# A change to a kernel

A Trainium2 kernel in raw Bass. Each change is traced through the code before it is run; then its result is given, and at the end why.

## The inputs

From the reference program:

~~~python
D_MODEL = 1024
BATCH = 1
SEQ = 256
DEPTH = 2
DEC_BATCH = 8
DEC_SEQ = 4
PAST_LEN = 2048
PAGE_SIZE = 128
N_EVEN = (DEPTH + 1) // 2
N_ODD = DEPTH // 2
H_A = 4
DK_A = D_MODEL // 16
DV_A = D_MODEL // 8
GK_RANK = 16
GATE_NORM = 16.0
GLA_CHUNK = 16
POOL_WINDOWS = (2, 4, 8, 16)
POOL_CH = D_MODEL // 2
POOL_GROUP = POOL_CH // len(POOL_WINDOWS)
POOL_BUF = max(POOL_WINDOWS) - 1
IN_A = 2 * H_A * DK_A + 2 * H_A * DV_A + GK_RANK + POOL_CH
MIX_A = H_A * DV_A + POOL_CH
H_C = 4
DK_C = D_MODEL // H_C
DV_C = 2 * DK_C
RET_CHUNK = 64
IN_C = 2 * H_C * DK_C + 2 * H_C * DV_C
MIX_C = H_C * DV_C
N_EXPERTS = 64
N_GROUPS = 8
TOPK_GROUPS = 4
TOP_K = 8
D_EXPERT = D_MODEL // 4
D_SHARED = D_MODEL // 4
ROUTED_SCALE = 2.5
P_DIM = 256
ALPHA = (2.0 * DEPTH) ** 0.25
BETA = (8.0 * DEPTH) ** -0.25
NORM_EPS = 1e-5
kernel_name = 'gla_pool_retnet_moe_deepnorm_step'
F32 = jnp.float32
~~~

The reference program's inputs, by name, type and shape:

~~~text
x_prompt: float32 [1, 256, 1024]
x_sample: float32 [8, 4, 1024]
state_gla: float32 [1, 8, 4, 64, 128]
state_pool: float32 [1, 8, 15, 512]
state_ret: float32 [1, 8, 4, 256, 512]
p_prompt: float32 [2, 1, 256, 256]
p_sample: float32 [2, 8, 4, 256]
w_in_a: float32 [1, 1024, 2064]
w_gk2: float32 [1, 16, 256]
b_gk: float32 [1, 256]
g_norm_a: float32 [1, 128]
w_pool: float32 [1, 4, 128, 128]
b_pool: float32 [1, 4, 128]
pool_scale: float32 [1, 512]
w_out_a: float32 [1, 1024, 1024]
w_in_c: float32 [1, 1024, 6144]
w_out_c: float32 [1, 2048, 1024]
ln1_g: float32 [2, 1024]
ln1_b: float32 [2, 1024]
ln2_g: float32 [2, 1024]
ln2_b: float32 [2, 1024]
w_router: float32 [2, 1024, 64]
router_bias: float32 [2, 64]
w_exp_gate: float32 [2, 64, 1024, 256]
w_exp_up: float32 [2, 64, 1024, 256]
w_exp_down: float32 [2, 64, 256, 1024]
w_sh_gate: float32 [2, 1024, 256]
w_sh_up: float32 [2, 1024, 256]
w_sh_down: float32 [2, 256, 1024]
w_ple_gate: float32 [2, 1024, 1024]
w_ple_proj: float32 [2, 256, 1024]
~~~

## The kernel

This version passes the check below. Parts that the changes do not touch are left out, as marked.

~~~python
from contextlib import ExitStack
import numpy as np
import concourse.bass as bass
from concourse import mybir
F32 = mybir.dt.float32
F32R = mybir.dt.float32r
U32 = mybir.dt.uint32
I32 = mybir.dt.int32
ALU = mybir.AluOpType
ACT = mybir.ActivationFunctionType
AX = mybir.AxisListType
P = 128
D = 1024
# ... lines 14 to 17 left out
TS = NSEQ * DSEQ
T = SEQ + TS
CH = [(0, 128), (128, 128), (256, TS)]
ORD = (2, 0, 1)
KC = D // P
DEPTH = 2
H = 4
# ... lines 25 to 33 left out
E = 64
# ... lines 35 to 42 left out
BLK = 64
PAIRS = E // 2
MOE_PANELS = 3 * PAIRS - 1
SLOTS = 6
PW = 4096
# ... lines 48 to 54 stand in the diff
        self.ap, self.size, self.at = ap, size, 0
    def take(self, n):
        a = self.ap[:, self.at:self.at + n]
        self.at += n
        assert self.at <= self.size, (self.at, self.size)
        return a
def constants():
# ... lines 62 to 88 left out
    ds = np.zeros((P, H, TS))
# ... lines 90 to 122 left out
def group_order():
    g = []
    def xt(tag, chunks):
        g.extend((tag, j, q) for j in chunks for q in range(2))
    def out(tag, chunks=range(3)):
        g.extend((tag, j, n) for j in chunks for n in range(2))
# ... lines 129 to 131 left out
    for l in range(DEPTH):
# ... lines 133 to 150 left out
        else:
            for kind, h, i in odd_schedule():
# ... lines 153 to 164 left out
                elif kind == "norm":
                    g.append(("rms", h, i))
                elif kind in ("out", "fold"):
                    g.append((f"out{l}", "fold" if kind == "fold" else h, i))
                else:
                    g.append((kind, h, i))
        if l % 2 == 0:
            out(f"out{l}")
# ... lines 173 to 179 stand in the diff
        out(f"pw{l}", ORD)
        g.extend((f"fold{l}", n) for n in range(2))
        for j in ORD:
            xt(f"xTc{l}", (j,))
            out(f"pg{l}", (j,))
    return g
ODD_GROUPS = ("qkh", "vv", "vstrips", "gg", "ratt", "kT", "kTs", "roT", "roTs", "sn", "sp", "rms", "out1")
def plan_groups():
    at, used, nxt, banks = {}, [0] * 8, 0, 8
    for name in group_order():
# ... lines 190 to 196 stand in the diff
        else:
            banks = 7 if name[0] in ODD_GROUPS else 8
            b = nxt % banks
            nxt += 1
        at[name] = (b, used[b])
        used[b] += 1
# ... lines 203 to 218 left out
def trunk(nc, A, O, C):
    GRP = plan_groups()
    PANELS = plan_panels()
    NUM, n = {}, 0
    for name, _ in PANELS:
# ... lines 224 to 233 left out
    with ExitStack() as ctx:
# ... lines 235 to 237 left out
        def sem(*name):
            key = "_".join(map(str, name))
            if key not in names:
                names[key] = ctx.enter_context(nc.semaphore(key))
            return names[key]
        W = sb("weights", SLOTS * PW)
        Xb = sb("x_tok", 3 * D)
        XTb = sb("x_feat", KC * T)
        LNb = sb("ln_rows", 2 * D)
        CC = sb("const", C[0].shape[1])
        SIDE = sb("side", 2048)
        SMb = sb("small", 480)
        ASZ = 16830
        AR = sb("arena", ASZ)
# ... lines 252 to 257 stand in the diff
        cc = Cut(CC[:, :], C[0].shape[1])
        ident, tri = cc.take(P), cc.take(P)
        iota = cc.take(BLK * 5)
        slotc = cc.take(3)
# ... lines 262 to 269 left out
        rbias = sm.take(E)
# ... lines 271 to 273 left out
        colmax, flagf = sm.take(1), sm.take(1)
        flagi = sm.take(1).bitcast(I32)
# ... lines 276 to 344 left out
        SC, SEL, MK, MR, MSK, CUM = (a.take(3 * E).rearrange("p (j e) -> p j e", j=3) for _ in range(6))
        G8 = a.take(24 * 8).rearrange("p (g k) -> p g k", g=24)
        GS, RK = a.take(24), a.take(24)
        GT8, GE8 = (a.take(192) for _ in range(2))
# ... lines 349 to 359 stand in the diff
        HH = [a.take(DE) for _ in range(2)]
        HT = [a.take(2 * P).rearrange("p (c t) -> p c t", c=2) for _ in range(2)]
        YS = [SIDE[:, D * i:D * i + D] for i in range(2)]
        XGT = [XTb[:, D * i:D * i + D].rearrange("p (c t) -> p c t", c=KC) for i in range(2)]
        a = Cut(AR[:, mark:], ASZ - mark)
        YK = [a.take(TOPK * w).rearrange("p (k n) -> p k n", k=TOPK) for w in (YW, D - YW)]
        YS4 = XTb[:, 0:2 * D].rearrange("p (k n) -> p k n", k=2)
# ... lines 367 to 371 left out
        bank_full = [sem("bank_full", b) for b in range(8)]
        bank_free = [sem("bank_emptied", b) for b in range(8)]
        slot_full = [sem("panel_landed", s) for s in range(SLOTS)]
        phase_end = sem("phase_end")
        def bank(name):
            return PS[:, GRP[name][0], :]
# ... lines 378 to 386 left out
        def full(eng, name):
            b, u = GRP[name]
            eng.wait_ge(bank_full[b], u + 1)
        def emptied(eng, name):
            b, u = GRP[name]
            eng.wait_ge(bank_free[b], u + 1)
# ... lines 393 to 395 left out
        class Steps:
# ... lines 397 to 403 left out
            def run(self, ins):
                ins.then_inc(self.sem, 1)
                self.n += 1
                self.last = (self.sem, self.n)
            def free(self, ins, name):
                b, u = GRP[name]
                ins.then_inc(bank_free[b], 1)
                self.last = (bank_free[b], u + 1)
# ... lines 412 to 418 left out
            def tell(self, ins, s):
                k = self.counts.get(id(s), 0) + 1
                self.counts[id(s)] = k
                ins.then_inc(s, 1)
                self.last = (s, k)
            def phase(self):
                self.phases += 1
                self.after.nop().then_inc(phase_end, 1)
# ... lines 427 to 439 left out
        def tokens(eng, dst, src, s):
            pr, sa = src
            eng.dma_start(dst[:, 0:2, :], pr.rearrange("(j p) n -> p j n", p=P)).then_inc(s, 16)
            eng.dma_start(dst[0:TS, 2, :], sa).then_inc(s, 16)
# ... lines 444 to 447 left out
        def norm_rows(eng, l, k):
            for i, nm in enumerate((f"ln{k}_g", f"ln{k}_b")):
                eng.dma_start(norm_place(l, k)[i], A[nm][l:l + 1, :].broadcast_to([P, D])).then_inc(sem("ln_in", l, k), 16)
        @block.sync
        def _(sp):
            def wait_slot(num):
                if num >= SLOTS:
                    g = LAST[num - SLOTS]
                    if g[0].startswith("moe"):
                        sp.wait_ge(bank_full[g[2]], GRP[(g[0],)][g[2]] + g[1] + 1)
# ... lines 458 to 479 left out
            tokens(sp, X, (A["x_prompt"][0], A["x_sample"].rearrange("b s d -> (b s) d")), sem("x_in"))
            for l in range(DEPTH):
                if l % 2 == 0:
# ... lines 483 to 485 left out
                    sp.dma_start(wglr, wi.rearrange("(p c) n -> p c n", c=KC)[:, :, GCOL:GCOL + RANK]).then_inc(g, 16)
                    sp.dma_start(wgk2[0:RANK, :], A["w_gk2"][0]).then_inc(g, 16)
                    sp.dma_start(bgk, A["b_gk"][0].rearrange("(f p) -> p f", p=P), allow_slow_non_contiguous=True).then_inc(g, 16)
                    panel(("qk",), split_cols(wi, 0))
                    sp.dma_start(CE, C[1]).then_inc(sem("even_table"), 16)
                    sp.dma_start(spl[0:NSEQ * PBUF, :], A["state_pool"][0].rearrange("b t c -> (b t) c")).then_inc(sem("old_inputs"), 16)
                    panel(("v",), split_cols(wi, VCOL))
                    sp.dma_start(gnorm, A["g_norm_a"][0].rearrange("(p o) -> p o", o=1), allow_slow_non_contiguous=True).then_inc(s, 16)
                    sp.dma_start(bpool, A["b_pool"][0].rearrange("g p -> p g"), allow_slow_non_contiguous=True).then_inc(s, 16)
                    sp.dma_start(pscale, A["pool_scale"][0].rearrange("(g p) -> p g", p=P), allow_slow_non_contiguous=True).then_inc(s, 16)
                    sp.dma_start(wpool.rearrange("p (g n) -> p g n", g=4), A["w_pool"][0].rearrange("g c d -> c g d")).then_inc(s, 16)
                    panel(("u",), split_cols(wi, UCOL))
                    for f in range(2):
                        for r in range(2):
                            sp.dma_start(gs0[64 * r:64 * r + 64, f, :, :],
                                         A["state_gla"][0][:, 2 * f + r].rearrange("b k v -> k b v")).then_inc(s, 16)
# ... lines 502 to 517 left out
                base = GRP[(f"moe{l}",)]
                def expert_panel(num, e0, k, dst=None, s=None):
# ... lines 520 to 525 left out
                    for q, (w, e) in enumerate(halves):
                        if isinstance(e, int):
                            src = w[l, e:e + 1]
                        else:
                            src = w[l, bass.ds(e, 1)]
                        c = KC if k < 2 else 2
                        sp.dma_start(dst[:, 2048 * q:2048 * q + 2048],
                                     src.rearrange("o (p c) n -> (o p) (c n)", c=c)).then_inc(s, 16)
                for pr in range(2):
# ... lines 535 to 543 stand in the diff
                def two_pairs(it):
                    for u in range(2):
                        for k in range(3):
                            if isinstance(it, int) and u == 1 and k == 2:
                                continue
                            b = 5 if k == 2 else 2
                            sp.wait_ge(bank_full[b], base[b] + u - 1 + 2 * it)
                            expert_panel(n0 + 3 * u + k, 4 * it + 2 * u, k)
                with sp.Fori(1, PAIRS // 2 - 1) as it:
                    two_pairs(it)
                two_pairs(PAIRS // 2 - 1)
                tp = lambda w: w.rearrange("(f p) n -> p f n", p=P)
                panel((f"dp{l}",), two(tp(A["w_sh_down"][l]), tp(A["w_ple_proj"][l]),
                                       lambda x: x.rearrange("p (f n) -> p f n", f=2)))
                for n in range(2):
# ... lines 559 to 565 stand in the diff
                    with sp.Fori(0, 4) as m:
                        with sp.Fori(0, PAIRS) as pr:
                            sp.wait_ge(sem("ov_y", l), m * PAIRS + pr + 1)
                            for k in range(3):
# ... lines 570 to 576 left out
                    sp.wait_ge(sem("ov_y", l), 4 * PAIRS + 1)
# ... lines 578 to 811 left out
        def _(pe):
            st = Steps(pe, None)
            order = iter(group_order())
            def begin(name):
                assert next(order) == name, name
                b, u = GRP[name]
                if u:
                    pe.wait_ge(bank_free[b], u)
                return PS[:, b, :]
            def end(ins, name):
                b, u = GRP[name]
                ins.then_inc(bank_full[b], 1)
                st.last = (bank_full[b], u + 1)
            def transpose_x(tag, j, ready=None):
# ... lines 826 to 828 left out
                xc = X[0:r, j, :].rearrange("p (m c) -> p c m", c=KC)
# ... lines 830 to 869 left out
            for l in range(DEPTH):
# ... lines 871 to 883 left out
                            tok((f"out{l}", j, n), lambda c: MTE[:, c, o:o + r], lambda c: w[:, c, :], r, 8)
                    fold(f"out{l}")
                st.phase()
# ... lines 887 to 893 stand in the diff
                    for c in range(KC):
                        last = pe.matmul(ps[0:r, E * j:E * j + E], XT[:, c, o:o + r], wr[:, c, :],
                                         start=(c == 0), stop=(c == KC - 1))
                end(last, (f"router{l}",))
                landed(pe, (f"shgu{l}",))
                sg = wp(NUM[(f"shgu{l}",)]).rearrange("p (m c n) -> p m c n", m=2, c=KC)
                def shared(f):
# ... lines 901 to 913 stand in the diff
                        pe.matmul(ps[0:r, E * j:E * j + E], ones[:, 0:r], MSK[:, jj, :], start=(jj == 0), stop=False)
                    last = pe.matmul(ps[0:r, E * j:E * j + E], tri[0:r, 0:r], MSK[0:r, j, :], start=(j == 0), stop=True)
                for f in range(2):
# ... lines 917 to 923 stand in the diff
                n0 = NUM[(f"moe{l}",)]
# ... lines 925 to 932 stand in the diff
                    for c in range(4):
                        for j, (o, r) in enumerate(CH):
# ... lines 935 to 940 stand in the diff
                        for s in range(2):
                            rhs = w[s].rearrange("p (m c n) -> p m c n", m=2, c=KC)[:, :, c, :]
                            last = pe.matmul(ps[64 * s:64 * s + 64, :], XGT[u][:, c, 64 * s:64 * s + 64], rhs,
                                             start=(c == 0), stop=(c == KC - 1))
                    return last
                def turn_hidden(u, ps):
                    hc = HH[u].rearrange("p (m c) -> p c m", c=2)
                    for c in range(2):
                        last = pe.transpose(ps[:, c * P:c * P + P], hc[:, c, :], ident)
                    return last
                def down(u, n, w, ps):
                    wd = w.rearrange("p (s c n) -> p s c n", s=2, c=2)
                    for c in range(2):
                        for s in range(2):
# ... lines 955 to 964 stand in the diff
                for b in range(7):
                    pe.wait_ge(bank_free[b], base[b])
                def two_pairs(it):
# ... lines 968 to 976 stand in the diff
                            n = n0 + 3 * u + k
# ... lines 978 to 985 stand in the diff
                        pe.wait_ge(bank_free[3], base[3] + pr + 1)
                        if isinstance(it, int) and u == 1:
                            wd = LASTW
                            pe.wait_ge(sem("last_down_in"), 32 * (l + 1))
                        else:
                            n = n0 + 3 * u + 2
                            wd = wp(n)
                            pe.wait_ge(slot_full[n % SLOTS], 32 * (n // SLOTS + 1) + 32 * it)
                        for h in range(2):
                            pe.wait_ge(bank_free[4 + h], base[4 + h] + pr)
                            down(u, h, wd, PS[:, 4 + h, :]).then_inc(bank_full[4 + h], 1)
# ... lines 997 to 1008 stand in the diff
                            pe.wait_ge(sem("ov_onehot", l), s + 1)
                            meta(0, pr, PS[:, 6, :]).then_inc(sem("ov_meta", l), 1)
                            rows(0, 0, PS[:, 0, :])
                            rows(0, 1, PS[:, 1, :]).then_inc(sem("ov_rows", l), 1)
                            pe.wait_ge(sem("ov_xgt", l), s + 1)
                            pe.wait_ge(sem("ov_w", l), 96 * s + 96)
                            gate_up(0, last_panels[0:2], PS[:, 2, :]).then_inc(sem("ov_gu", l), 1)
                            pe.wait_ge(sem("ov_hidden", l), s + 1)
                            turn_hidden(0, PS[:, 3, :]).then_inc(sem("ov_hT", l), 1)
                            pe.wait_ge(sem("ov_hTc", l), s + 1)
                            down(0, 0, last_panels[2], PS[:, 4, :])
                            down(0, 1, last_panels[2], PS[:, 5, :]).then_inc(sem("ov_y", l), 1)
                    pe.wait_ge(sem("ov_yc", l), 4 * PAIRS)
# ... lines 1022 to 1051 left out
        def _(act):
# ... lines 1053 to 1061 left out
            def norm_root(l, k, i, j):
                act.wait_ge(sem("variance", l, k), i + 1)
                st.tell(act.activation(rstd[:, j:j + 1], bnag[:, 2 * j + 1:2 * j + 2], ACT.Sqrt, bias=eps), sem("std", l, k))
# ... lines 1065 to 1069 left out
            for l in range(DEPTH):
# ... lines 1071 to 1073 left out
                if l % 2 == 0:
# ... lines 1075 to 1078 left out
                    st.tell(st.after.activation(LB, LB, ACT.Ln, bias=ones[:, 0:1]), sem("log_term"))
                    act.wait_ge(sem("summed"), 1)
                    st.tell(act.activation(EB, LB, ACT.Exp, scale=1.0 / 16), sem("decays"))
                    st.tell(act.activation(EN, LB, ACT.Exp, scale=-1.0 / 16), sem("decays"))
                    act.wait_ge(sem("to_end"), 1)
                    st.tell(act.activation(KDF, KDF, ACT.Exp, scale=1.0 / 16), sem("decays"))
# ... lines 1085 to 1108 left out
                    for name, hs, ts in ((("oT", 0), slice(0, 2), slice(0, SEQ)), (("oT", 1), slice(2, 4), slice(0, SEQ)),
# ... lines 1110 to 1113 left out
                        st.tell(act.activation(SQE[:, hs, ts], ps, ACT.Square), sem("sq"))
# ... lines 1115 to 1125 left out
                else:
                    def one_sequence(h, b):
# ... lines 1128 to 1131 left out
                        st.tell(copy(KDB[b % 2], KH, scale=own_k[:, b:b + 1]), sem("sequence_keys"))
                    act.wait_ge(sem("odd_in"), 16)
                    for kind, h, i in odd_schedule():
# ... lines 1135 to 1165 left out
                        elif kind == "outp":
                            for g in range(2):
# ... lines 1168 to 1171 left out
                                st.tell(act.activation(RSQ[:, 2 * g:2 * g + 2, 0:SEQ], ps, ACT.Square), sem("squares", 0))
                                st.free(copy(ROT[:, 2 * g:2 * g + 2, 0:SEQ], ps), ("roT", h, g))
                        elif kind == "outs":
# ... lines 1175 to 1178 left out
                            st.tell(act.activation(RSQ[:, :, SEQ:T], ps, ACT.Square), sem("squares", 1))
# ... lines 1180 to 1189 left out
                            norm_root(l, 1, h, h)
                if l % 2 == 0:
                    for j in range(3):
                        if j == 2:
# ... lines 1194 to 1204 stand in the diff
                def shared(f):
                    full(act, (f"sh{l}", f))
                    st.free(act.activation(HSf[:, f, :], bank((f"sh{l}", f))[:, 0:T], ACT.Silu), (f"sh{l}", f))
                for f in range(2):
                    shared(f)
                full(act, (f"pT{l}",))
# ... lines 1211 to 1216 left out
                base = GRP[(f"moe{l}",)]
                def rows(u, q, ps):
                    return copy(XGT[u][:, 4 * q:4 * q + 4, :], ps.rearrange("p (c t) -> p c t", c=4))
                for q in range(2):
                    full(act, (f"rows{l}", q))
                    st.free(rows(0, q, bank((f"rows{l}", q))), (f"rows{l}", q))
                def two_pairs(it):
                    for u in range(2):
# ... lines 1225 to 1243 stand in the diff
                        with act.Fori(0, PAIRS) as pr:
                            s = m * PAIRS + pr
                            act.wait_ge(sem("ov_rows", l), s + 1)
                            rows(0, 0, PS[:, 0, :])
                            rows(0, 1, PS[:, 1, :]).then_inc(sem("ov_xgt", l), 1)
                            act.wait_ge(sem("ov_gu", l), s + 1)
                            act.activation(HS[0], PS[:, 2, 0:DE], ACT.Silu).then_inc(sem("ov_silu", l), 1)
                            act.wait_ge(sem("ov_hT", l), s + 1)
                            copy(HT[0], PS[:, 3, 0:256].rearrange("p (c t) -> p c t", c=2)).then_inc(sem("ov_hTc", l), 1)
# ... lines 1253 to 1280 left out
        def even_dve(dve, st, TT, TSc, STT):
# ... lines 1282 to 1286 left out
            st.tell(STT(LB, LX, -1.0, LX, ALU.mult, ALU.max), sem("gate_logits"))
# ... lines 1288 to 1293 left out
            for f in range(2):
                st.after
                ins = dve.tensor_tensor_scan(LB[:, f, :], keep, LX[:, f, :], 0.0, ALU.mult, ALU.add)
                if f:
                    st.tell(ins, sem("summed"))
# ... lines 1299 to 1301 left out
            for f in range(2):
                for k, (o, n, c) in enumerate(((0, SEQ, CA), (SEQ, TS, DSEQ))):
# ... lines 1304 to 1306 left out
                    if f and k:
                        st.tell(ins, sem("to_end"))
# ... lines 1309 to 1351 left out
            st.after.nop().then_inc(sem("states"), 1)
# ... lines 1353 to 1382 left out
            for j, (o, r) in enumerate(CH):
# ... lines 1384 to 1389 left out
                st.tell(TT(mix, mix, att, ALU.mult), sem("mixed"))
        def odd_dve(dve, st, TT, TSc, STT, norm, residual):
            gam = [1.0 - 2.0 ** (-5.0 - h) for h in range(H)]
            dve.wait_ge(sem("odd_in"), 16)
            for kind, h, i in odd_schedule():
                if kind == "qkh" and i % 2:
# ... lines 1396 to 1410 left out
                    st.tell(TT(RQ[:, 2 * m + 1, :], RT[:, 0, :], RT[:, 1, :], ALU.add), sem("roped"))
                elif kind == "scores":
                    st.after
                    for e in range(2):
                        ins = dve.tensor_copy(KS4[:, e], RQ[:, 2 + e, SEQ:T].unsqueeze(1).broadcast_to([P, 4, TS]))
                        if e:
                            st.tell(ins, sem("sample_keys"))
# ... lines 1418 to 1428 left out
                    for e in range(2):
                        ins = TT(QM[:, e], RT[:, e, 0:TS].unsqueeze(1).broadcast_to([P, NSEQ, TS]), own_q, ALU.mult)
                        if e:
                            st.tell(ins, sem("sample_queries"))
# ... lines 1433 to 1441 left out
                    st.tell(TT(KH[64:128, :], KSC[64:128, :], KH[64:128, :], ALU.subtract), sem("keys_split"))
# ... lines 1443 to 1447 left out
                    st.tell(TT(V4[96:128, :], v[96:128, :], V4[96:128, :], ALU.subtract), sem("values_split"))
# ... lines 1449 to 1464 left out
                elif kind == "fold" or kind == "out" and h < 2:
                    residual(1, h, i)
                    if i:
                        norm(1, 1, h, h, sem("x_mid", 1))
        def experts_dve(dve, st, TT, TSc, STT, l, x_half, norm):
            R3 = [P, 3, E]
            x_half(f"xTb{l}", range(3))
            st.run(dve.memset(MSK, 0.0))
            st.run(dve.memset(POS, -1.0))
# ... lines 1474 to 1481 stand in the diff
            for g in range(24):
                st.run(dve.max(G8[:, g, :], sel8[:, g, :]))
            st.after
            st.run(TT(GS, G8[:, :, 0], G8[:, :, 1], ALU.add))
# ... lines 1486 to 1508 left out
            st.after
            for j in range(3):
                st.run(dve.match_replace(MR[:, j, :], T8[:, j, :], MK[:, j, :], -2 * BIG))
# ... lines 1512 to 1518 stand in the diff
            st.after
            st.run(TSc(DEN, DEN, 1e-20, None, ALU.add))
            st.after
            st.run(dve.reciprocal(DEN, DEN))
            st.after
            for j in range(3):
                st.run(TSc(TAB[:, j, 0:E, 1], MR[:, j, :], DEN[:, j:j + 1], ROUTED, ALU.mult, ALU.mult))
            for j in range(3):
                st.run(dve.tensor_tensor_scan(SEL[:, j, :], ones[:, 0:E], MSK[:, j, :], 0.0, ALU.mult, ALU.add))
# ... lines 1528 to 1533 stand in the diff
                st.free(TT(HSf[:, f, :], HSf[:, f, :], bank((f"sh{l}", 2 + f))[:, 0:T], ALU.mult), (f"sh{l}", 2 + f))
            shared(0)
            full(dve, (f"cum{l}",))
            ps = bank((f"cum{l}",))
            st.run(STT(CUM[:, 0:2, :], ps[:, 0:2 * E].rearrange("p (j e) -> p j e", j=2), 1.0, MSK[:, 0:2, :], ALU.add, ALU.mult))
            st.run(STT(CUM[0:TS, 2, :], ps[0:TS, 2 * E:3 * E], 1.0, MSK[0:TS, 2, :], ALU.add, ALU.mult))
            st.free(dve.tensor_copy(PT[:, :, SEQ:T], ps[:, 256:256 + 2 * TS].rearrange("p (f t) -> p f t", f=2)), (f"cum{l}",))
            st.after
# ... lines 1542 to 1548 stand in the diff
                for j in range(3):
                    last = TT(OH[u][:, j], it_.unsqueeze(1).broadcast_to([P, 2, BLK]),
# ... lines 1551 to 1563 stand in the diff
            st.after
            onehot(0, 0, 0).then_inc(sem("onehot", l), 1)
# ... lines 1566 to 1601 stand in the diff
                dve.wait_ge(sem("scattered", l, 1), 16 * (PAIRS // 2))
                with dve.Fori(0, 4) as m:
                    with dve.Fori(0, PAIRS) as pr:
                        s = m * PAIRS + pr
                        onehot(0, pr, m * BLK + BLK).then_inc(sem("ov_onehot", l), 1)
                        dve.wait_ge(sem("ov_meta", l), s + 1)
                        meta(0, PS[:, 6, :]).then_inc(sem("ov_metac", l), 1)
# ... lines 1609 to 1611 left out
                        slot_rows(0).then_inc(sem("ov_lists", l), 1)
# ... lines 1613 to 1617 left out
                        dve.tensor_copy(YS[0][:, 512:1024], PS[:, 5, :]).then_inc(sem("ov_yc", l), 1)
# ... lines 1619 to 1628 left out
            def summed(i):
                j = ORD[i]
                r = CH[j][1]
                if i == 0:
                    dve.wait_ge(sem("y_samples"), 32 * (l + 1))
                    st.tell(TT(YS4[:, 0, :], YS4[:, 0, :], YS4[:, 1, :], ALU.add), sem("y_samples_summed"))
# ... lines 1635 to 1649 left out
            def gate(i):
                j = ORD[i]
                r = CH[j][1]
                for n in range(2):
# ... lines 1654 to 1658 left out
                    st.tell(TT(x, x, SG[n][0:r, :], ALU.add), sem("gated", l))
                st.after
                st.tell(dve.nop(), sem("x_out", l))
# ... lines 1662 to 1668 left out
        def _(dve):
            st = Steps(dve, sem("dve_steps"))
            TT, TSc, STT = dve.tensor_tensor, dve.tensor_scalar, dve.scalar_tensor_tensor
# ... lines 1672 to 1682 left out
            def norm(l, k, i, j, done, half=None):
# ... lines 1684 to 1690 left out
                st.tell(dve.bn_aggr(bnag[0:r, 2 * j:2 * j + 2], bnst[0:r, :]), sem("variance", l, k))
# ... lines 1692 to 1704 left out
            for l in range(DEPTH):
# ... lines 1706 to 1710 left out
                if l % 2 == 0:
                    for j in range(3):
                        for n in range(2):
                            residual(l, j, n)
                        norm(l, 1, j, j, sem("x_mid", l))
# ... lines 1716 to 1718 left out
        def even_pool(pool, st, store):
# ... lines 1720 to 1722 left out
            st.tell(pool.memset(QI, 0.0), sem("queries_zeroed"))
# ... lines 1724 to 1730 left out
            for g, w in enumerate(WINDOWS):
                for kind in range(2):
# ... lines 1733 to 1758 left out
                    ins = pool.tensor_tensor(dst, win, ext[:, :, PBUF:ln], ALU.subtract)
                    if kind:
                        st.tell(ins, sem("pool_d"))
# ... lines 1762 to 1777 left out
        def odd_pool(pool, st, store):
            def rows(x):
                return x.rearrange("(p e) v -> p e v", e=2)
            def load(k):
                h, i = k // (NSEQ + 1), k % (NSEQ + 1)
                if i:
                    pool.dma_start(S0[k % NS0], rows(A["state_ret"][0, i - 1, h])).then_inc(sem("s0_in", k % NS0), 16)
# ... lines 1785 to 1787 left out
            for k in range(n):
# ... lines 1789 to 1791 left out
                store(rows(O["ret_sample"][0, i - 1, h] if i else O["ret_prompt"][0, 0, h]), S0[k % NS0],
                      sem("s0_out", k % NS0))
                if k and k - 1 + NS0 < n:
                    slot_left(pool, k - 1 + NS0)
                    load(k - 1 + NS0)
            for i in range(NS0):
# ... lines 1798 to 1821 stand in the diff
                with pool.Fori(0, 4) as m:
                    with pool.Fori(0, PAIRS) as pr:
                        s = m * PAIRS + pr
# ... lines 1825 to 1828 left out
                        pool.sem_inc(sem("ov_rows_left", l), 1)
            pool.nop().then_inc(sem("all_scattered", l), 1)
            st.last = None
            for i, j in enumerate(ORD[1:]):
# ... lines 1833 to 1840 left out
                st.tell(pool.tensor_tensor(X[0:r, j, YW:D], F[0:r, j, YW:D], y[:, 0, :], ALU.add), sem("y_summed", l, 1))
        @block.gpsimd
        def _(pool):
# ... lines 1844 to 1849 left out
            st.after.nop().then_inc(sem("ones_set"), 1)
# ... lines 1851 to 1853 left out
            for l in range(DEPTH):
# ... lines 1855 to 1860 left out
                if l == DEPTH - 1:
                    for i, j in enumerate(ORD):
# ... lines 1863 to 1865 left out
                        store(dst, X[0:r, j, :], sem("stored"))
# ... lines 1867 to 1877 left out
def kernel(**inputs):
# ... lines 1879 to 1889 left out
    for i, a in enumerate(constants()):
        arrays[f"table_{i}"] = a
        tables.append(nc.dram_tensor(f"table_{i}", a.shape, F32, kind="ExternalInput").ap())
# ... lines 1893 to 1896 left out
~~~

## The check

Each version is built for the chip and then run in the instruction-level simulator with its race detector on. The run must end, and the outputs must be finite and agree with the reference within bounds. A version can fail by a data race, a semaphore race, a deadlock, NaN or inf, wrong values, a read of memory that it has not written, or a refusal by the build. The simulator fills memory that was never written with NaN and refuses most reads of bytes that still belong to an earlier tile.

## Change 1, to the kernel above

~~~diff
--- before.py
+++ after.py
@@ -48,7 +48,8 @@
 FAR = 4096.0
 BIG = 1e30
 YW = 704
-EP = E + 4
+EP = E + 8
+LOOP_USES = {0: PAIRS - 1, 1: PAIRS - 1, 6: PAIRS - 2}
 QCOL, KCOL, VCOL, RCOL, GCOL, UCOL = 0, 256, 512, 1024, 1536, 1552
 class Cut:
     def __init__(self, ap, size):
@@ -173,7 +174,8 @@
         xt(f"xTb{l}", range(3))
         g.append((f"router{l}",))
         g.extend((f"sh{l}", f) for f in (0, 2, 1))
-        g.extend(((f"pT{l}",), (f"cum{l}",), (f"sh{l}", 3), (f"flag{l}",), (f"lists{l}",)))
+        g.extend(((f"pT{l}",), (f"cum{l}",), (f"sh{l}", 3), (f"flag{l}",), (f"lists{l}", 0)))
+        g.append((f"lists{l}", 1))
         g.extend((f"rows{l}", q) for q in range(2))
         g.append((f"moe{l}",))
         out(f"shd{l}", ORD)
@@ -190,7 +192,7 @@
         if name[0].startswith("moe"):
             at[name] = list(used)
             for b in range(7):
-                used[b] += PAIRS
+                used[b] += LOOP_USES.get(b, PAIRS)
             continue
         if name[0] == "o4":
             b = 7
@@ -252,6 +254,7 @@
         SPLIT = sb("split", 1024, F32R)
         PS = ctx.enter_context(nc.psum_tensor("ps", [P, 8, 512], F32))
         yd = nc.dram_tensor("y_slots", (TOPK * T, D), F32, kind="Internal").ap()
+        xd = nc.dram_tensor("x_rows", (T, D), F32, kind="Internal").ap()
         X = Xb[:, :].rearrange("p (j n) -> p j n", j=3)
         XT = XTb[:, :].rearrange("p (c t) -> p c t", c=KC)
         LN = LNb[:, :].rearrange("p (k n) -> p k n", k=2)
@@ -349,11 +352,13 @@
         T8 = a.take(24).rearrange("p (j k) -> p j k", j=3)
         DEN = a.take(3)
         POS = a.take(3 * EP).rearrange("p (j e) -> p j e", j=3)
-        TAB = a.take(3 * EP * 2).rearrange("p (j e k) -> p j e k", j=3, e=EP)
+        TAB = a.take(3 * EP * 3).rearrange("p (j e k) -> p j e k", j=3, e=EP)
         OH = [a.take(3 * P).rearrange("p (j a k) -> p j a k", j=3, a=2) for _ in range(2)]
-        META = [a.take(4) for _ in range(2)]
+        META = [a.take(6) for _ in range(2)]
         GATE = [a.take(1) for _ in range(2)]
         SI = [a.take(1).bitcast(U32) for _ in range(2)]
+        GI = [a.take(1).bitcast(U32) for _ in range(2)]
+        XG = [a.take(D) for _ in range(2)]
         PIN = a.take(3 * PD).rearrange("p (j n) -> p j n", j=3)
         WR = a.take(KC * E)
         HS = [a.take(DE) for _ in range(2)]
@@ -535,9 +540,9 @@
                     for k in range(3):
                         if NUM[(f"shgu{l}",)] + (4 if l % 2 == 0 else 2) == n0 + 3 * pr + k:
                             sp.wait_ge(phase_end, 4 * (2 * l + 1))
-                            sp.dma_start(WR, A["w_router"][l].rearrange("(p c) n -> p (c n)", c=KC)).then_inc(sem("router_in", l), 16)
-                            sp.dma_start(rbias, A["router_bias"][l:l + 1, :].broadcast_to([P, E])).then_inc(sem("rbias_in", l), 16)
-                            tokens(sp, PIN, (A["p_prompt"][l, 0], A["p_sample"][l].rearrange("b s d -> (b s) d")), sem("p_in", l))
+                            sp.dma_start(WR, A["w_router"][l].rearrange("(p c) n -> p (c n)", c=KC)).then_inc(sem("router_in"), 16)
+                            sp.dma_start(rbias, A["router_bias"][l:l + 1, :].broadcast_to([P, E])).then_inc(sem("rbias_in"), 16)
+                            tokens(sp, PIN, (A["p_prompt"][l, 0], A["p_sample"][l].rearrange("b s d -> (b s) d")), sem("p_in"))
                         wait_slot(n0 + 3 * pr + k)
                         expert_panel(n0 + 3 * pr + k, 2 * pr, k)
                 expert_panel(None, E - 2, 2, LASTW, sem("last_down_in"))
@@ -559,7 +564,7 @@
                     panel((f"pg{l}", n), split_cols(A["w_ple_gate"][l], 512 * n))
                 for b in (2, 5):
                     sp.wait_ge(bank_full[b], base[b] + PAIRS)
-                sp.wait_ge(sem("flag_ready", l), 1)
+                sp.wait_ge(sem("flag_ready"), l + 1)
                 go = sp.value_load(flagi[0:1, 0:1], min_val=0, max_val=1)
                 with sp.If(go > 0):
                     sp.sem_inc(sem("ov_y", l), 1)
@@ -887,7 +892,7 @@
                 for j in range(3):
                     transpose_x(f"xTb{l}", j, (sem("x_mid", l), j + 1))
                 have_xt(f"xTb{l}")
-                pe.wait_ge(sem("router_in", l), 16)
+                pe.wait_ge(sem("router_in"), 16 * (l + 1))
                 ps = begin((f"router{l}",))
                 wr = WR.rearrange("p (c n) -> p c n", c=KC)
                 for j, (o, r) in enumerate(CH):
@@ -901,13 +906,13 @@
                     feat((f"sh{l}", f), lambda c: sg[:, f // 2, c, P * (f % 2):P * (f % 2) + P])
                 for f in (0, 2, 1):
                     shared(f)
-                pe.wait_ge(sem("p_in", l), 32)
+                pe.wait_ge(sem("p_in"), 32 * (l + 1))
                 ps = begin((f"pT{l}",))
                 for f in range(2):
                     for j in range(2):
                         last = pe.transpose(ps[:, P * (2 * f + j):P * (2 * f + j) + P], PIN[:, j, P * f:P * f + P], ident)
                 end(last, (f"pT{l}",))
-                pe.wait_ge(sem("chosen", l), 1)
+                pe.wait_ge(sem("chosen"), l + 1)
                 ps = begin((f"cum{l}",))
                 for j, (o, r) in enumerate(CH):
                     for jj in range(j):
@@ -917,7 +922,7 @@
                     last = pe.transpose(ps[:, 256 + TS * f:256 + TS * f + TS], PIN[0:TS, 2, P * f:P * f + P], ident[0:TS, 0:TS])
                 end(last, (f"cum{l}",))
                 shared(3)
-                pe.wait_ge(sem("colmax", l), 1)
+                pe.wait_ge(sem("colmax"), l + 1)
                 ps = begin((f"flag{l}",))
                 end(pe.transpose(ps[0:1, 0:P], colmax, ident), (f"flag{l}",))
                 base = GRP[(f"moe{l}",)]
@@ -925,8 +930,8 @@
                 def meta(u, pr, ps):
                     for j, (o, r) in enumerate(CH):
                         tb = TAB[0:r, j].rearrange("p e k -> p (e k)")
-                        rhs = tb[:, 4 * pr:4 * pr + 4] if isinstance(pr, int) else tb[:, bass.ds(4 * pr, 4)]
-                        last = pe.matmul(ps[:, 0:4], OH[u][0:r, j].rearrange("p a k -> p (a k)"), rhs,
+                        rhs = tb[:, 6 * pr:6 * pr + 6] if isinstance(pr, int) else tb[:, bass.ds(6 * pr, 6)]
+                        last = pe.matmul(ps[:, 0:6], OH[u][0:r, j].rearrange("p a k -> p (a k)"), rhs,
                                          start=(j == 0), stop=(j == 2))
                     return last
                 def rows(u, q, ps):
@@ -935,6 +940,11 @@
                             xc = X[0:r, j, :].rearrange("p (m c) -> p c m", c=KC)
                             last = pe.matmul(ps[:, c * P:c * P + P], xc[:, 4 * q + c, :],
                                              OH[u][0:r, j].rearrange("p a k -> p (a k)"), start=(j == 0), stop=(j == 2))
+                    return last
+                def turn_rows(u, q, ps):
+                    xc = XG[u].rearrange("p (m c) -> p c m", c=KC)
+                    for c in range(4):
+                        last = pe.transpose(ps[:, c * P:c * P + P], xc[:, 4 * q + c, :], ident)
                     return last
                 def gate_up(u, w, ps):
                     for c in range(KC):
@@ -955,10 +965,12 @@
                             last = pe.matmul(ps[64 * s:64 * s + 64, :], HT[u][:, c, 64 * s:64 * s + 64],
                                              wd[:, s, c, 512 * n:512 * n + 512], start=(c == 0), stop=(c == 1))
                     return last
-                pe.wait_ge(sem("onehot", l), 1)
-                end(meta(0, 0, begin((f"lists{l}",))), (f"lists{l}",))
+                for k in range(2):
+                    pe.wait_ge(sem("onehot", l), k + 1)
+                    end(meta(k, k, begin((f"lists{l}", k))), (f"lists{l}", k))
+                pe.wait_ge(sem("gathered", 0), 8 * PAIRS * l + 16)
                 for q in range(2):
-                    end(rows(0, q, begin((f"rows{l}", q))), (f"rows{l}", q))
+                    end(turn_rows(0, q, begin((f"rows{l}", q))), (f"rows{l}", q))
                 assert next(order) == (f"moe{l}",)
                 for q in range(2):
                     emptied(pe, (f"rows{l}", q))
@@ -968,9 +980,6 @@
                     for u in range(2):
                         v = 1 - u
                         pr = 2 * it + u
-                        pe.wait_ge(sem("onehot", l), pr + 2)
-                        pe.wait_ge(bank_free[6], base[6] + pr)
-                        meta(v, pr + 1, PS[:, 6, :]).then_inc(bank_full[6], 1)
                         for q in range(2):
                             pe.wait_ge(bank_free[q], base[q] + pr)
                         for k in range(2):
@@ -978,8 +987,15 @@
                             pe.wait_ge(slot_full[n % SLOTS], 32 * (n // SLOTS + 1) + 32 * it)
                         pe.wait_ge(bank_free[2], base[2] + pr)
                         gate_up(u, [wp(n0 + 3 * u), wp(n0 + 3 * u + 1)], PS[:, 2, :]).then_inc(bank_full[2], 1)
-                        for q in range(2):
-                            rows(v, q, PS[:, q, :]).then_inc(bank_full[q], 1)
+                        tail = isinstance(it, int)
+                        if not (tail and u):
+                            pe.wait_ge(sem("gathered", v), 8 * PAIRS * l + 16 + 16 * (it + u))
+                            for q in range(2):
+                                turn_rows(v, q, PS[:, q, :]).then_inc(bank_full[q], 1)
+                        if not tail:
+                            pe.wait_ge(sem("onehot", l), pr + 3)
+                            pe.wait_ge(bank_free[6], base[6] + pr)
+                            meta(u, pr + 2, PS[:, 6, :]).then_inc(bank_full[6], 1)
                         pe.wait_ge(bank_free[2], base[2] + pr + 1)
                         pe.wait_ge(bank_free[3], base[3] + pr)
                         turn_hidden(u, PS[:, 3, :]).then_inc(bank_full[3], 1)
@@ -997,12 +1013,12 @@
                 with pe.Fori(0, PAIRS // 2 - 1) as it:
                     two_pairs(it)
                 two_pairs(PAIRS // 2 - 1)
-                pe.wait_ge(sem("flag_ready", l), 1)
+                pe.wait_ge(sem("flag_ready"), l + 1)
                 last_panels = [wp(n0 + MOE_PANELS - 3 + k) for k in range(3)]
                 go = pe.value_load(flagi[0:1, 0:1], min_val=0, max_val=1)
                 with pe.If(go > 0):
                     for b in range(7):
-                        pe.wait_ge(bank_free[b], base[b] + PAIRS)
+                        pe.wait_ge(bank_free[b], base[b] + LOOP_USES.get(b, PAIRS))
                     with pe.Fori(0, 4) as m:
                         with pe.Fori(0, PAIRS) as pr:
                             s = m * PAIRS + pr
@@ -1194,11 +1210,13 @@
                             keep_strips(f"out{l}")
                         norm_root(l, 1, j, j)
                 st.phase()
-                act.wait_ge(sem("x_mid", l), 3)
+                for j, (o, r) in enumerate(CH):
+                    act.wait_ge(sem("x_mid", l), j + 1)
+                    act.dma_start(xd[o:o + r, :], X[0:r, j, :]).then_inc(sem("x_rows"), 16)
                 norm_rows(act, l, 2)
                 x_half(f"xTb{l}", range(3))
                 full(act, (f"router{l}",))
-                act.wait_ge(sem("scores_cleared", l), 1)
+                act.wait_ge(sem("scores_cleared"), l + 1)
                 ps = bank((f"router{l}",))
                 st.run(act.activation(SC[:, 0:2, :], ps[:, 0:2 * E].rearrange("p (j e) -> p j e", j=2), ACT.Sigmoid))
                 st.free(act.activation(SC[0:TS, 2, :], ps[0:TS, 2 * E:3 * E], ACT.Sigmoid), (f"router{l}",))
@@ -1225,19 +1243,21 @@
                         pr = 2 * it + u
                         act.wait_ge(bank_full[2], base[2] + pr + 1)
                         act.activation(HS[u], PS[:, 2, 0:DE], ACT.Silu).then_inc(sem("silu", l), 1)
-                        for q in range(2):
-                            act.wait_ge(bank_full[q], base[q] + pr + 1)
-                            rows(1 - u, q, PS[:, q, :]).then_inc(bank_free[q], 1)
+                        if not (isinstance(it, int) and it and u):
+                            for q in range(2):
+                                act.wait_ge(bank_full[q], base[q] + pr + 1)
+                                rows(1 - u, q, PS[:, q, :]).then_inc(bank_free[q], 1)
                         act.wait_ge(bank_full[3], base[3] + pr + 1)
                         copy(HT[u], PS[:, 3, 0:256].rearrange("p (c t) -> p c t", c=2)).then_inc(bank_free[3], 1)
                         act.wait_ge(bank_full[5], base[5] + pr + 1)
-                        if not isinstance(it, int):
+                        if not (isinstance(it, int) and it == 0):
                             act.wait_ge(sem("scattered", l, u), 16 * it)
                         copy(YS[u][:, 512:1024], PS[:, 5, :]).then_inc(bank_free[5], 1)
                 two_pairs(0)
-                with act.Fori(1, PAIRS // 2) as it:
+                with act.Fori(1, PAIRS // 2 - 1) as it:
                     two_pairs(it)
-                act.wait_ge(sem("flag_ready", l), 1)
+                two_pairs(PAIRS // 2 - 1)
+                act.wait_ge(sem("flag_ready"), l + 1)
                 go = act.value_load(flagi[0:1, 0:1], min_val=0, max_val=1)
                 with act.If(go > 0):
                     with act.Fori(0, 4) as m:
@@ -1474,8 +1494,8 @@
             st.run(dve.memset(TAB, 0.0))
             st.after
             emptied(dve, (f"router{l}",))
-            dve.wait_ge(sem("rbias_in", l), 16)
-            dve.wait_ge(sem("scores_cleared", l), 1)
+            dve.wait_ge(sem("rbias_in"), 16 * (l + 1))
+            dve.wait_ge(sem("scores_cleared"), l + 1)
             st.run(TT(SEL, SC, rbias.unsqueeze(1).broadcast_to(R3), ALU.add))
             sel8 = SEL.rearrange("p j (g k) -> p (j g) k", g=EG)
             st.after
@@ -1512,7 +1532,7 @@
             st.after
             st.run(TSc(MSK[:, 0:2, :], MR[:, 0:2, :], -1.5 * BIG, None, ALU.is_lt))
             st.run(TSc(MSK[0:TS, 2, :], MR[0:TS, 2, :], -1.5 * BIG, None, ALU.is_lt))
-            st.after.nop().then_inc(sem("chosen", l), 1)
+            st.after.nop().then_inc(sem("chosen"), 1)
             st.run(TT(MR, SC, MSK, ALU.mult))
             st.after
             st.run(dve.tensor_reduce(DEN, MR, AX.X, ALU.add))
@@ -1528,6 +1548,7 @@
             st.after
             for j in range(3):
                 st.run(TSc(TAB[:, j, 0:E, 0], SEL[:, j, :], float(T), slotc[:, j:j + 1], ALU.mult, ALU.add))
+                st.run(TSc(TAB[:, j, 0:E, 2], SEL[:, j, :], 0.0, slotc[:, j:j + 1], ALU.mult, ALU.add))
             def shared(f):
                 full(dve, (f"sh{l}", 2 + f))
                 emptied(dve, (f"sh{l}", f))
@@ -1542,7 +1563,7 @@
             st.run(TSc(POS[:, 0:2, 0:E], CUM[:, 0:2, :], -1.0, None, ALU.add))
             st.run(TSc(POS[0:TS, 2, 0:E], CUM[0:TS, 2, :], -1.0, None, ALU.add))
             st.after
-            st.tell(dve.tensor_reduce(colmax, POS, AX.XY, ALU.max), sem("colmax", l))
+            st.tell(dve.tensor_reduce(colmax, POS, AX.XY, ALU.max), sem("colmax"))
             def onehot(u, pr, off):
                 pos = POS[:, :, 2 * pr:2 * pr + 2] if isinstance(pr, int) else POS[:, :, bass.ds(2 * pr, 2)]
                 it_ = iota[:, 0:BLK] if isinstance(off, int) else iota[:, bass.ds(off, BLK)]
@@ -1551,13 +1572,16 @@
                               pos[:, j].unsqueeze(2).broadcast_to([P, 2, BLK]), ALU.is_equal)
                 return last
             def meta(u, ps):
-                return dve.tensor_copy(META[u], ps[:, 0:4])
+                return dve.tensor_copy(META[u], ps[:, 0:6])
+            def gather_rows(u, ps):
+                TSc(GI[u][0:64, :], ps[0:64, 2:3], FAR + T, None, ALU.add)
+                return TSc(GI[u][64:128, :], ps[64:128, 5:6], FAR + T, None, ALU.add)
             def gates(u):
                 dve.tensor_copy(GATE[u][0:64, :], META[u][0:64, 1:2])
-                return dve.tensor_copy(GATE[u][64:128, :], META[u][64:128, 3:4])
+                return dve.tensor_copy(GATE[u][64:128, :], META[u][64:128, 4:5])
             def slot_rows(u):
                 TSc(SI[u][0:64, :], META[u][0:64, 0:1], FAR, None, ALU.add)
-                return TSc(SI[u][64:128, :], META[u][64:128, 2:3], FAR, None, ALU.add)
+                return TSc(SI[u][64:128, :], META[u][64:128, 3:4], FAR, None, ALU.add)
             def hidden(u):
                 return STT(HH[u], HS[u], GATE[u], PS[:, 2, DE:2 * DE], ALU.mult, ALU.mult)
             base = GRP[(f"moe{l}",)]
@@ -1566,36 +1590,46 @@
             full(dve, (f"flag{l}",))
             st.free(dve.tensor_reduce(flagf[0:1, :], bank((f"flag{l}",))[0:1, 0:P], AX.X, ALU.max), (f"flag{l}",))
             st.after
-            st.tell(TSc(flagi[0:1, :], flagf[0:1, :], BLK - 0.5, None, ALU.is_gt), sem("flag_ready", l))
-            full(dve, (f"lists{l}",))
-            st.free(meta(0, bank((f"lists{l}",))), (f"lists{l}",))
-            st.after
-            gates(0)
+            st.tell(TSc(flagi[0:1, :], flagf[0:1, :], BLK - 0.5, None, ALU.is_gt), sem("flag_ready"))
             onehot(1, 1, 0).then_inc(sem("onehot", l), 1)
+            for k in range(2):
+                full(dve, (f"lists{l}", k))
+                gather_rows(k, bank((f"lists{l}", k))).then_inc(sem("gather_rows"), 1)
+                st.free(meta(k, bank((f"lists{l}", k))), (f"lists{l}", k))
+            st.after
+            gates(0).then_inc(sem("gates", l), 1)
+            dve.wait_ge(bank_full[GRP[(f"lists{l}", 0)][0]], GRP[(f"lists{l}", 0)][1] + 1)
+            onehot(0, 2, 0).then_inc(sem("onehot", l), 1)
             shared(1)
             def two_pairs(it):
                 for u in range(2):
                     v = 1 - u
                     pr = 2 * it + u
-                    dve.wait_ge(bank_full[6], base[6] + pr + 1)
-                    dve.wait_ge(bank_free[4], base[4] + pr)
-                    meta(v, PS[:, 6, :]).then_inc(bank_free[6], 1)
-                    dve.wait_ge(bank_free[6], base[6] + pr + 1)
-                    gates(v).then_inc(sem("gates", l), 1)
-                    onehot(u, pr + 2, 0).then_inc(sem("onehot", l), 1)
+                    head, tail = (isinstance(it, int) and it == k for k in (0, PAIRS // 2 - 1))
+                    if not (tail and u):
+                        dve.wait_ge(bank_free[4], base[4] + pr)
+                        gates(v).then_inc(sem("gates", l), 1)
                     dve.wait_ge(bank_full[2], base[2] + pr + 1)
                     dve.wait_ge(sem("silu", l), pr + 1)
                     dve.wait_ge(sem("gates", l), pr + 1)
                     hidden(u).then_inc(bank_free[2], 1)
-                    if not isinstance(it, int):
+                    if not head:
                         dve.wait_ge(sem("scattered", l, u), 16 * it)
                     slot_rows(u).then_inc(sem("slot_rows", l), 1)
+                    if not tail:
+                        dve.wait_ge(bank_full[6], base[6] + pr + 1)
+                        dve.wait_ge(sem("gathered", u), 8 * PAIRS * l + 16 * it + 16)
+                        gather_rows(u, PS[:, 6, :]).then_inc(sem("gather_rows"), 1)
+                        dve.wait_ge(sem("slot_rows", l), pr + 1)
+                        meta(u, PS[:, 6, :]).then_inc(bank_free[6], 1)
+                        onehot(v, pr + 3, 0).then_inc(sem("onehot", l), 1)
                     dve.wait_ge(bank_full[4], base[4] + pr + 1)
                     dve.tensor_copy(YS[u][:, 0:512], PS[:, 4, :]).then_inc(bank_free[4], 1)
             two_pairs(0)
-            with dve.Fori(1, PAIRS // 2) as it:
+            with dve.Fori(1, PAIRS // 2 - 1) as it:
                 two_pairs(it)
-            dve.wait_ge(sem("flag_ready", l), 1)
+            two_pairs(PAIRS // 2 - 1)
+            dve.wait_ge(sem("flag_ready"), l + 1)
             go = dve.value_load(flagi[0:1, 0:1], min_val=0, max_val=1)
             with dve.If(go > 0):
                 dve.wait_ge(sem("scattered", l, 0), 16 * (PAIRS // 2))
@@ -1798,24 +1832,44 @@
                 pool.wait_ge(sem("s0_out", i), 16 * ((n - i + NS0 - 1) // NS0))
         def experts_pool(pool, st, store, l):
             st.run(pool.memset(SC[:, 2, :], 0.0))
-            st.after.nop().then_inc(sem("scores_cleared", l), 1)
+            st.after.nop().then_inc(sem("scores_cleared"), 1)
             st.last = None
             base = GRP[(f"moe{l}",)]
+            for u in range(2):
+                st.run(pool.memset(XG[u], 0.0))
             last_slot = pool.to_reg(TOPK * T - 1)
+            last_row = pool.to_reg(T - 1)
+            def gather(u, s):
+                pool.sem_inc(sem("scatters_begun"))
+                pool.indirect_dma_start(XG[u], None, xd, bass.IndirectOffsetOnAxis(ap=GI[u], axis=0),
+                                        bounds_check=last_row, oob_is_err=False).then_inc(s, 16)
             def scatter(u, s):
                 pool.sem_inc(sem("scatters_begun"))
                 pool.indirect_dma_start(yd, bass.IndirectOffsetOnAxis(ap=SI[u], axis=0), YS[u], None,
                                         bounds_check=last_slot, oob_is_err=False).then_inc(s, 16)
-            with pool.Fori(0, PAIRS // 2) as it:
+            pool.wait_ge(sem("x_rows"), 48 * (l + 1))
+            st.after
+            for u in range(2):
+                pool.wait_ge(sem("gather_rows"), PAIRS * l + u + 1)
+                gather(u, sem("gathered", u))
+            def two_pairs(it):
                 for u in range(2):
                     pr = 2 * it + u
+                    if not isinstance(it, int):
+                        for q in range(2):
+                            pool.wait_ge(bank_full[q], base[q] + pr)
+                        pool.wait_ge(sem("gather_rows"), PAIRS * l + pr + 3)
+                        gather(u, sem("gathered", u))
                     pool.wait_ge(sem("slot_rows", l), pr + 1)
                     for b in (4, 5):
                         pool.wait_ge(bank_free[b], base[b] + pr + 1)
                     scatter(u, sem("scattered", l, u))
+            with pool.Fori(0, PAIRS // 2 - 1) as it:
+                two_pairs(it)
+            two_pairs(PAIRS // 2 - 1)
             for u in range(2):
                 pool.wait_ge(sem("scattered", l, u), 16 * (PAIRS // 2))
-            pool.wait_ge(sem("flag_ready", l), 1)
+            pool.wait_ge(sem("flag_ready"), l + 1)
             go = pool.value_load(flagi[0:1, 0:1], min_val=0, max_val=1)
             with pool.If(go > 0):
                 pool.sem_inc(sem("ov_rows_left", l), 1)
~~~

### Trace

1. Hunks in order.
- `EP` becomes 72, and `LOOP_USES` sets loop counts of 31, 31 and 30 for banks 0, 1 and 6.
- `lists` becomes two groups. DRAM `xd` is added, `TAB` has three columns, `META` six, and `GI` and `XG` are new in the arena.
- SP: `router_in`, `rbias_in`, `p_in` and `flag_ready` lose their layer suffix.
- PE: `meta` covers six columns. `turn_rows` from `XG` replaces `rows` in the main loop, and `meta` runs two pairs ahead.
- ACT: writes X to `xd`, skips one row copy, and peels the last trip.
- DVE: `gather_rows`, new column offsets, reordered loop. `colmax`, `chosen` and `scores_cleared` are merged.
- Pool: clears `XG`, gathers two pairs ahead, and peels the last trip.

2. Are the indices right? `slot_rows` adds FAR to SEL*T + slotc. The first choice has SEL = 1 and must give the token's own slot, so slotc = token - T - FAR. Column 2 holds slotc, and `gather_rows` adds FAR + T, which gives the token. An empty slot has 0 in PSUM, so GI = 4096 + T, above `T - 1`, and `oob_is_err=False` skips it. The `XG` row keeps zeros or older finite rows, since both buffers are memset and `st.after` stands before the first gather. One pair spans columns 6pr to 6pr+5: slot 0/3, gate 1/4, token 2/5. All three readers use exactly these.

3. Ranges. PE `meta(u, pr + 2)` runs for pr 0 to 29, so its last pair is 31, columns 186 to 191. DVE `onehot(v, pr + 3)` reaches pair 32, POS columns 64 and 65, inside 72 and memset to -1.

4. Bank counts. Rows in banks 0/1: pairs 1 to 31, 31 uses. PE skips tail u=1, and ACT skips `isinstance(it, int) and it and u`, the same pair. At pr=31 PE waits for `base[q] + 31`, exactly the total. Bank 6: 30 metas and 30 frees. Banks 2 to 5 keep 32. The overflow branch waits by `LOOP_USES`. SP's printed waits use banks 2 and 5 only.

5. One-hot counts. Before the loop there are pairs 0, 1 and 2, so 3. PE waits `pr + 3` for pair pr+2: pr=0 needs 3, pr=1 needs 4 (DVE trip 0), pr=29 needs 32. OH[v] is rewritten with pair pr+3 after `bank_full[6] >= base + pr + 1`. Its former reader, meta of pair pr+1, was an earlier PE matmul, and the Trainium skill's TensorE page has matmuls completing in program order. OH[0] for pair 2 is guarded by the wait on lists 0.

6. Gather counts. Each u has 1 + 15 gathers, 256 per layer, which is `8 * PAIRS`. PE at u=0 asks 16 + 16it of gathered[1] (pair 2it+1), and at u=1 asks 16 + 16(it+1) of gathered[0] (pair 2it+2). The tail at it=15, u=0 asks 256, and that value is reached. `gather_rows` counts 2 + 30 = 32, and Pool asks pr+3 up to 32. DVE rewrites GI[u] only after the gather of pair pr has fully landed, so one gather per semaphore is in flight; this meets the DMA page's warning about shared semaphores.

7. Can a gather overwrite `XG[u]` while PE reads it? The prologue rows need not be in banks 0 and 1, so `base[q] + pr` at pr=0 might not cover them. The third `gather_rows` needs bank 6 full from PE's meta at pr=0, which follows the turns of pairs 0 and 1. That closes it, and the same holds for later trips.

8. META and GATE. `meta(u)` overwrites META[u] after waiting on `slot_rows` pr+1, and the gate of pair pr was taken one trip earlier. `gates(v)` reads META[v] written in trip pr-1; its wait on `bank_free[4] >= base + pr` is met by the DVE copy placed after that meta on a strict FIFO engine. At pr=0, `st.after` covers it. The gates count starts at 1, hidden needs pr+1, and the total of 32 meets the tail.

9. Is there a wait cycle? PE at pr needs the gather of pair pr+1, issued by Pool in trip pr-1 after scatter pr-2. That needs only down(pr-2) and its copies, plus DVE trip pr-1, which needs gate_up and meta of pr-1. Both lie earlier in PE order. DVE's `gathered` wait at pr concerns a gather Pool issued two trips back. No edge returns to a later event.

10. Prologue. `lists` 0 and 1 and then rows follow `group_order`. Eight groups earlier lie router, sh0, sh2 and sh1, freed by ACT or by `shared(0)` before they are needed. The extra group also rotates layer 1's banks, where rotation switches between 7 and 8. Those schedules are left out, but `begin` still waits on each reuse.

11. `xd`. ACT waits `x_mid` j+1 before each DMA, and Pool waits all 48 per layer, so every row is written before a gather. Later writes to X follow waits that depend on these gathers. Layer 1's writes follow layer 0's gathers through PE's waits.

12. Does `turn_rows` give the layout of `rows`? Transposing `xc[:, 4q+c, :]` yields feature m by slot, the same as the one-hot product. Four 128-wide blocks fill one bank, with nothing to accumulate. Overflow still uses `rows` with OH[0], and its `META` offsets changed with the table.

13. Merged semaphores add the same amount per layer and are waited at (l+1) multiples. Layer 1's increments follow layer 0's waits through the phases. `tell` counts across layers by semaphore, so `st.last` stays right. Seven duplicates go and four names arrive. No printed line waits on `scatters_begun`, which gathers now also raise.

14. Space. The arena grows by 12 + 240 + 4 + 2 + 2048 = 2306 words. `mark` and some takes are left out, so the total cannot be formed; `Cut.take` would refuse an overrun. XG's first memset shares the entry point of the existing SC memset, whose guard is unprinted.

15. Weighing. No printed line yields a fault. The riskiest new access is the gather into `XG[u]` against PE's transposes, closed by Pool's wait on `gather_rows` at pr+3. Residual risk lies in arena space, the rotated banks of layer 1 and `scatters_begun`. The forecast is a pass.

Verdict before the run: it passes the check (chance of passing: 79 in 100).

### Result

The version passed the check. It also gave the right result on a Trainium2 chip.

## Why change 1 passed

A near version deadlocked:

~~~text
DeadlockException: Deadlock detected!
simulate(): machine quiescent with 10 timeline(s) still parked — deadlock:
  The program has branches, so an instruction said to be still to come may never run.
  Core 0: DVE is stuck at I-4901 (TensorScalarPtr, kernel.py:1586): gates_0 (Sem235) is 31 and must be >= 32. Everything found on this core that adds to it has run; DVE I-4888 (TensorCopy, kernel.py:1581) is the last in program order.
  Core 0: PE is stuck at I-1422 (EventSemaphore, just before kernel.py:959): bank_emptied_2 (Sem110) is 41 and must be >= 42. DVE I-4901 (TensorScalarPtr, kernel.py:1586) would add 1, but DVE is stuck at it; 39 more instructions would add to it.
[cut]
~~~

From that version to this one:

~~~diff
--- before.py
+++ after.py
@@ -1598,5 +1598,5 @@
                 st.free(meta(k, bank((f"lists{l}", k))), (f"lists{l}", k))
             st.after
-            gates(0)
+            gates(0).then_inc(sem("gates", l), 1)
             dve.wait_ge(bank_full[GRP[(f"lists{l}", 0)][0]], GRP[(f"lists{l}", 0)][1] + 1)
             onehot(0, 2, 0).then_inc(sem("onehot", l), 1)
@@ -1841,4 +1841,5 @@
             last_row = pool.to_reg(T - 1)
             def gather(u, s):
+                pool.sem_inc(sem("scatters_begun"))
                 pool.indirect_dma_start(XG[u], None, xd, bass.IndirectOffsetOnAxis(ap=GI[u], axis=0),
                                         bounds_check=last_row, oob_is_err=False).then_inc(s, 16)
~~~

The easiest place to break was the last trip: the gate for each pair is made one trip ahead, as in the old loop, but the last trip no longer makes one. In the loop, `gates(v).then_inc(sem("gates", l), 1)` stands under `if not (tail and u)`, so it runs 31 times for 32 pairs. Yet `hidden` waits on `sem("gates", l)` for pr + 1, which is 32 at pr = 31. The missing count comes from before the loop: `gates(0).then_inc(sem("gates", l), 1)`, after `st.after`.

The near version had a bare `gates(0)`. Its message says DVE is stuck because gates_0 "is 31 and must be >= 32", with everything that adds to it already run. Earlier trips passed because each trip's own `gates(v)`, made for the next pair, filled the count. PE then waits for a bank 2 release (41, needs 42) that the stuck `hidden` would give.

The old loop ran `gates` in all 32 trips, so a bare `gates(0)` before it was harmless there. The deciding rule comes from the code and the message: the increments that can run must reach the largest value waited for. A missing one would leave a chip waiting too, likely; that was not run. The passing version was right on the chip.

The trace in hindsight. Step 8 decided it: "The gates count starts at 1, hidden needs pr+1, and the total of 32 meets the tail". Recounted, that is 1 before the loop plus 31 inside it, against a wait for 32 at pr = 31. The counts of steps 4, 5 and 6 also hold: 31 row uses, 30 metas, 32 one-hots needed at pr = 29, and 256 per `gathered` semaphore and layer. Step 2 inferred the contents of `slotc`. Steps 10 and 14 rested on left-out lines: layer 1's bank schedule and the start of the arena. The pass settles that the arena fits and that these left-out parts work as built.

To carry over. When a software-pipelined loop's last trip is peeled and drops a producer, add the prologue's increments to the loop's and compare the sum with the wait in the final trip, for every semaphore that the dropped instruction raised.
